# A change to a kernel

A Trainium2 kernel in Tile for eight cores. Each change is traced through the code before it is run; then its result is given, and at the end why.

## The inputs

From the reference program:

~~~python
D_MODEL = 1024
BATCH = 1
SEQ = 512
DEPTH = 2
MEM_LEN = 256
HEAD_DIM = 64
DA_HEADS = 4
DA_V_DIM = 2 * HEAD_DIM
GQ_HEADS = 8
GQ_KV_HEADS = 2
GQ_REP = GQ_HEADS // GQ_KV_HEADS
MX_HEADS = 4
MX_HEAD_DIM = 128
BRANCH_W = 512
N_BRANCHES = 3
GRID_W = 64
ROPE_THETA = 10000.0
Q_BLOCK = 128
NORM_EPS = 1e-6
N_GROUPS = 4
EXPERTS_PER_GROUP = 8
N_EXPERTS = N_GROUPS * EXPERTS_PER_GROUP
TOP_K = 2
D_EXPERT = 512
MOE_BLOCK = 128
IN_WIDTHS = (DA_HEADS * 2 * HEAD_DIM,
             DA_HEADS * 2 * HEAD_DIM,
             DA_HEADS * DA_V_DIM,
             GQ_HEADS * HEAD_DIM,
             GQ_KV_HEADS * HEAD_DIM,
             GQ_KV_HEADS * HEAD_DIM,
             MX_HEADS * MX_HEAD_DIM,
             N_BRANCHES * D_MODEL)
D_IN = sum(IN_WIDTHS)
kernel_name = 'hybrid_diffattn_axialgqa_memxattn_hiermoe'
F32 = jnp.float32
_drawn_inputs = setup_float32
def setup_float32(seed: int = 0) -> dict:
    key = jax.random.key(0)
    ks = jax.random.split(key, 32)
    def nrm(k, shape, scale):
        return jax.random.normal(k, shape, F32) * scale
    def gain(k, shape):
        return 1.0 + 0.02 * jax.random.normal(k, shape, F32)
    D = D_MODEL
    return {
        'x': nrm(ks[0], (BATCH, SEQ, D), 1.0),
        'mem': nrm(ks[1], (BATCH, MEM_LEN, D), 1.0),
        'mem_norm_g': gain(ks[2], (D,)),
        'w_mem_kv': nrm(ks[3], (D, 2 * MX_HEADS * MX_HEAD_DIM), D ** -0.5),
        'norm1_g': gain(ks[4], (DEPTH, D)),
        'w_in': nrm(ks[5], (DEPTH, D, D_IN), D ** -0.5),
        'lam_q1': nrm(ks[6], (DEPTH, HEAD_DIM), 0.1),
        'lam_k1': nrm(ks[7], (DEPTH, HEAD_DIM), 0.1),
        'lam_q2': nrm(ks[8], (DEPTH, HEAD_DIM), 0.1),
        'lam_k2': nrm(ks[9], (DEPTH, HEAD_DIM), 0.1),
        'subln_g': gain(ks[10], (DEPTH, DA_V_DIM)),
        'q_norm_g': gain(ks[11], (DEPTH, HEAD_DIM)),
        'k_norm_g': gain(ks[12], (DEPTH, HEAD_DIM)),
        'w_up_a': nrm(ks[13], (DEPTH, BRANCH_W, D), BRANCH_W ** -0.5),
        'w_up_b': nrm(ks[14], (DEPTH, BRANCH_W, D), BRANCH_W ** -0.5),
        'w_up_c': nrm(ks[15], (DEPTH, BRANCH_W, D), BRANCH_W ** -0.5),
        'w_out': nrm(ks[16], (DEPTH, D, D), D ** -0.5),
        'norm2_g': gain(ks[17], (DEPTH, D)),
        'w_router_group': nrm(ks[18], (DEPTH, D, N_GROUPS), D ** -0.5),
        'b_router_group': nrm(ks[19], (DEPTH, N_GROUPS), 0.01),
        'w_router_expert': nrm(ks[20], (DEPTH, D, N_EXPERTS), D ** -0.5),
        'b_router_expert': nrm(ks[21], (DEPTH, N_EXPERTS), 0.01),
        'w_exp_gate': nrm(ks[22], (DEPTH, N_EXPERTS, D, D_EXPERT), D ** -0.5),
        'w_exp_up': nrm(ks[23], (DEPTH, N_EXPERTS, D, D_EXPERT), D ** -0.5),
        'w_exp_down': nrm(ks[24], (DEPTH, N_EXPERTS, D_EXPERT, D), D_EXPERT ** -0.5),
        'final_norm_g': gain(ks[25], (D,)),
    }
def setup_float32(seed=0):
    import zlib
    import numpy as np
    out = dict(_drawn_inputs(seed))
    spreads = {}
    factors = {'mem_norm_g': 4.774,
     'q_norm_g': 5.048,
     'k_norm_g': 5.954,
     'b_router_group': 4.12,
     'b_router_expert': 3.202,
     'final_norm_g': 7.845,
     'lam_q2': 4.334,
     'subln_g': 2.837}
    for name, (base, spread) in spreads.items():
        noise = np.random.default_rng([zlib.crc32(name.encode()), seed]).standard_normal(out[name].shape)
        drawn = base * np.exp(spread * noise) if base else spread * noise
        out[name] = __import__('jax').numpy.asarray(drawn.astype(out[name].dtype))
    for name, factor in factors.items():
        out[name] = (out[name] * factor).astype(out[name].dtype)
    return out
def setup_inputs():
    return {k: jnp.asarray(v).astype(jnp.bfloat16) for k, v in setup_float32(0).items()}
~~~

## The kernel

This version passes the check below. Parts that the changes do not touch are left out, as marked.

~~~python
import math
import numpy as np
import concourse.bass as bass
import concourse.tile as tile
from concourse import mybir
F16 = mybir.dt.float16
BF = mybir.dt.bfloat16
F32 = mybir.dt.float32
I32 = mybir.dt.int32
AF = mybir.ActivationFunctionType
ALU = mybir.AluOpType
AX = mybir.AxisListType
ET = mybir.EngineType
RG = [list(range(8))]
EPS = 1e-6
ALL = (ET.Pool, ET.Activation, ET.PE, ET.DVE, ET.SP)
def input_shard_spec():
    return {"x": (None, ("core_a", "core_b", "hbm"), None)}
def _tables():
    tok = 4 * np.arange(128)[:, None] + np.arange(4)[None, :]
    inv1 = 10000.0 ** (-np.arange(0, 64, 2) / 64.0)
    a1 = tok[:, :, None] * inv1
    inv2 = 10000.0 ** (-np.arange(0, 32, 2) / 32.0)
    a2 = np.concatenate([(tok // 64)[:, :, None] * inv2, (tok % 64)[:, :, None] * inv2], -1)
    def blocks(a):
        c, s = np.cos(a), np.sin(a)
        return np.stack([np.concatenate([c, c], -1), np.concatenate([-s, s], -1)], 1)
    return np.ascontiguousarray(np.stack([blocks(a1), blocks(a2)])).astype(np.float16)
def kernel(tc, ins, outs):
    nc = tc.nc
    PE, V, A, G, SP = nc.tensor, nc.vector, nc.scalar, nc.gpsimd, nc.sync
    DEP = mybir.DependencyInfo(mybir.DependencyClass.Sync, mybir.DependencyReason.DATA)
    def after(a, b):
        tc.add_manual_dep(a.ins, b.ins.name, DEP, reason="gate")
# ... lines 35 to 66 left out
    small[:, 0:16] = np.tile(64.0 + 128.0 * np.arange(4), 4)[None, :]
    small[:, 16:21] = np.arange(5)
    d_small = nc.inline_tensor(small, "small")
    with (
        tc.sbuf_pool(name="cp", bufs=1) as cp,
        tc.sbuf_pool(name="wp", bufs=1) as wp,
        tc.sbuf_pool(name="sp", bufs=1) as sb,
# ... lines 74 to 76 left out
    ):
        def ps32(name="ps", shape=(128, 512)):
            return psp.tile(list(shape), F32, name=name, tag="ps")
        def ps16(name="pt", shape=(128, 1024)):
            return psp.tile(list(shape), F16, name=name, tag="ps")
        def S(shape, dt, name, tag=None):
            return sb.tile(shape, dt, name=name, tag=tag or name)
        recent = []
        def load(out, in_, gate=None, deep=3):
            m = SP.dma_start(out=out, in_=in_)
            if gate is not None:
                after(m, gate)
            if len(recent) >= deep:
                after(m, recent[-deep])
            recent.append(m)
            return m
        xb = S([64, 1024], BF, "xb", "mp")
        SP.dma_start(out=xb[:], in_=ins["x"][0])
        c_all = cp.tile([128, 768], F16, name="c_all")
        SP.dma_start(out=c_all[:], in_=d_cst[:, :])
        idn = c_all[:, 0:128]
        upp = c_all[:, 128:256]
        sel_r = c_all[:, 256:512].rearrange("p (t s) -> p t s", t=4)
        iota = c_all[:, 512:640]
        ones = c_all[:, 640:768]
        graw = cp.tile([42, 128], BF, name="graw")
        A.dma_start(out=graw[0:16, :], in_=ins["norm1_g"][:, :].rearrange("l (k p) -> (l k) p", p=128))
        A.dma_start(out=graw[16:32, :], in_=ins["norm2_g"][:, :].rearrange("l (k p) -> (l k) p", p=128))
        A.dma_start(out=graw[32:40, :], in_=ins["mem_norm_g"][:].rearrange("(k p) -> k p", p=128))
        A.dma_start(out=graw[40:42, :], in_=ins["subln_g"][:, :])
        w4 = wp.tile([128, 8, 512], BF, name="w4")
        wg = wp.tile([128, 8, 384], BF, name="wg")
        wup = wp.tile([128, 12, 128], BF, name="wup")
        wo = wp.tile([128, 1024], BF, name="wo")
        xg_ = wp.tile([128, 4, 8, 512], BF, name="w_eg")
        xu_ = wp.tile([128, 4, 8, 512], BF, name="w_eu")
        xd_ = wp.tile([128, 4, 4, 1024], BF, name="w_ed")
        def w_in(l):
            return ins["w_in"][l].rearrange("(k p) c -> p k c", p=128)
        def load_qkv(l, half=None, gate=None, deep=3):
            for kh in (range(2) if half is None else (half,)):
                for lo, n, off in ((0, 128, sp_q), (128, 64, sp_ka), (192, 64, sp_kb), (256, 64, sp_va), (320, 64, sp_vb)):
                    load(w4[:, 4 * kh:4 * kh + 4, lo:lo + n], w_in(l)[:, 4 * kh:4 * kh + 4, bass.ds(off, n)], gate, deep)
        def load_cq(l, gate=None):
            load(w4[:, :, 384:512], w_in(l)[:, :, bass.ds(sp_pair * 128 + 2304, 128)], gate)
        def load_gates(l, gate=None):
            v = ins["w_in"][l].rearrange("(k p) c -> p k c", p=128)
            for b in range(3):
                load(wg[:, :, 128 * b:128 * b + 128], v[:, :, bass.ds(sp_pid * 128 + 2816 + 1024 * b, 128)], gate)
        def load_mid(l, gate=None):
            for b, nm in enumerate(("w_up_a", "w_up_b", "w_up_c")):
                load(wup[:, 4 * b:4 * b + 4, :], ins[nm][l].rearrange("(f p) c -> p f c", p=128)[:, :, bass.ds(sp_pid * 128, 128)], gate)
            load(wo[:], ins["w_out"][l, bass.ds(sp_pid * 128, 128), :], gate)
        def expert_loads(l):
            for nms in (("w_exp_gate", "w_exp_up"), ("w_exp_down",)):
                for j in range(4):
                    for nm in nms:
                        dst = dict(w_exp_gate=xg_, w_exp_up=xu_, w_exp_down=xd_)[nm]
                        vw = ins[nm][l, bass.ds(sp_pid + 8 * j, 1)].rearrange("o (k p) c -> p (o k) c", p=128)
                        n = vw.shape[1] // 4
                        for h in range(4):
                            yield dst[:, j, n * h:n * h + n, :], vw[:, n * h:n * h + n, :]
        queues = [expert_loads(l) for l in range(2)]
        def load_exp(l, n, gate=None):
            for _ in range(n):
                nxt = next(queues[l], None)
                if nxt:
                    load(nxt[0], nxt[1], gate, 5)
        memb = xd_[:, 3, 0:2, :]
        wmk = xd_[:, 3, 2:4, :].rearrange("p a (b c) -> p (a b) c", c=256)
        tyt = cp.tile([128, 16], F32, name="tyt")
        tR = cp.tile([128, 2, 4, 64], F16, name="tR")
        gqk = cp.tile([128, 2, 2, 64], BF, name="gqk")
        SP.dma_start(out=gqk[:, :, 0], in_=ins["q_norm_g"][:, :].partition_broadcast(128))
        SP.dma_start(out=gqk[:, :, 1], in_=ins["k_norm_g"][:, :].partition_broadcast(128))
        load(memb, ins["mem"][0].rearrange("(t p) d -> p t d", p=128), None, 99)
        load_qkv(0, 0, None, 99)
        lamv = S([128, 4, 2, 64], BF, "lamv", "y16b")
        wr_raw = S([128, 2, 8, 36], BF, "wr_raw", "gy")
        brow = cp.tile([64, 2, 36], BF, name="brow")
        sml = cp.tile([128, 24], F32, name="sml")
        g2r = cp.tile([64, 1024], BF, name="g2r")
        def rest_loads(gate):
            after(SP.dma_start(out=tyt[:], in_=d_ty[bass.ds(sp_gqa, 1)].rearrange("o p c -> p (o c)")), gate)
            SP.dma_start(out=tR[:], in_=d_rope[bass.ds(sp_gqa, 1)].rearrange("o p s t e -> p (o s) t e"))
            load_cq(0, gate)
            wmv_ = ins["w_mem_kv"][:, :].rearrange("(k p) c -> p k c", p=128)
            load(wmk[:, :, 0:128], wmv_[:, :, bass.ds(sp_pair * 128, 128)], gate)
            load(wmk[:, :, 128:256], wmv_[:, :, bass.ds(sp_pair * 128 + 512, 128)], gate)
            load_gates(0)
            for i, nm in enumerate(("lam_q1", "lam_k1", "lam_q2", "lam_k2")):
                SP.dma_start(out=lamv[:, i], in_=ins[nm][:, :].partition_broadcast(128))
            load_mid(0)
            SP.dma_start(out=g2r[:], in_=ins["norm2_g"][0].partition_broadcast(64))
            load_exp(0, 12)
            for l in range(2):
                SP.dma_start(out=wr_raw[:, l, :, 0:4], in_=ins["w_router_group"][l].rearrange("(k p) c -> p k c", p=128))
                SP.dma_start(out=wr_raw[:, l, :, 4:36], in_=ins["w_router_expert"][l].rearrange("(k p) c -> p k c", p=128))
            SP.dma_start(out=brow[:, :, 0:4], in_=ins["b_router_group"][:, :].partition_broadcast(64))
            SP.dma_start(out=brow[:, :, 4:36], in_=ins["b_router_expert"][:, :].partition_broadcast(64))
            SP.dma_start(out=sml[:], in_=d_small[:, :])
        mhalf = cp.tile([128, 8], F32, name="mhalf")
        V.memset(mhalf[:], -0.5)
        junk = cp.tile([128, 8], F16, name="junk")
        A.activation(out=junk[:], in_=mhalf[:], func=AF.Square)
        x16f = cp.tile([128, 1024], F16, name="x16")
        V.memset(x16f[64:128, :], 0.0)
        x16 = x16f[0:64, :]
        V.tensor_copy(out=x16, in_=xb[:])
        gcol = cp.tile([128, 42], F32, name="gcol")
        def gains():
            ps = ps32("psg")
            PE.matmul(ps[:, 0:42], lhsT=graw[:], rhs=idn[0:42, 0:42], start=True, stop=True)
            V.tensor_copy(out=gcol[:], in_=ps[:, 0:42])
        def warm(n):
            ps = ps32("psw")
            for _ in range(n):
                PE.matmul(ps[:], lhsT=idn, rhs=c_all[:, 0:512], start=True, stop=True)
        def rstd_of(ss, n, cols, scale, nm):
            ms = S([n, cols], F32, "ms" + nm)
            V.tensor_scalar(out=ms[:], in0=ss, scalar1=scale, scalar2=EPS, op0=ALU.mult, op1=ALU.add)
            r = S([n, cols], F32, "rs" + nm)
            G.tensor_tensor(out=r[:], in0=ms[:], in1=mhalf[0:n, 0:cols], op=ALU.pow)
            return r
        def x_rstd(srcs, copy=False):
            ss = S([64, 2], F32, "ss")
            for h in range(2):
                sq = S([64, 512], F16, f"sq{h}", ("sqh", "ptm_")[h])
                if h and not copy:
                    V.scalar_tensor_tensor(out=sq[:], in0=srcs[h], scalar=1.0, in1=srcs[h], op0=ALU.mult, op1=ALU.mult, accum_out=ss[:, h:h + 1])
                    continue
                A.activation(out=sq[:], in_=srcs[h], func=AF.Square, accum_out=ss[:, h:h + 1])
            if copy:
                V.tensor_copy(out=x16[:, 0:512], in_=srcs[0])
            st = S([64, 1], F32, "st")
            V.tensor_scalar(out=st[:], in0=ss[:, 0:1], scalar1=1024.0 * EPS, scalar2=None, op0=ALU.add)
            ms = S([64, 1], F32, "msx")
            V.tensor_scalar(out=ms[:], in0=ss[:, 1:2], scalar1=st[:], scalar2=1.0 / 1024, op0=ALU.add, op1=ALU.mult)
            r = S([64, 1], F32, "rsx")
            G.tensor_tensor(out=r[:], in0=ms[:], in1=mhalf[0:64, 0:1], op=ALU.pow)
            if copy:
                V.tensor_copy(out=x16[:, 512:1024], in_=srcs[1])
            return r
        gsub, wr, mco = {}, {}, {}
        tB = cp.tile([128, 2, 4, 4, 64], F16, name="tB")
        def prep_rope(l):
            if l == 0:
                V.tensor_scalar(out=gqk[:], in0=gqk[:], scalar1=tyt[:, 0:1], scalar2=tyt[:, 1:2], op0=ALU.mult, op1=ALU.add)
            t = tB
            for b in range(4):
                gv = gqk[:, l, b // 2]
                V.tensor_tensor(out=t[:, 0, :, b], in0=tR[:, 0], in1=gv.unsqueeze(1).to_broadcast([128, 4, 64]), op=ALU.mult)
                for h in range(2):
                    V.tensor_tensor(out=t[:, 1, :, b, 32 * h:32 * h + 32], in0=tR[:, 1, :, 32 * h:32 * h + 32],
                                    in1=gv[:, 32 - 32 * h:64 - 32 * h].unsqueeze(1).to_broadcast([128, 4, 32]), op=ALU.mult)
        def prep_lam():
            lp = S([128, 2, 2, 64], F32, "lp", "dgm")
            for i in range(2):
                V.tensor_tensor(out=lp[:, i], in0=lamv[:, 2 * i], in1=lamv[:, 2 * i + 1], op=ALU.mult)
            ls = cp.tile([128, 2, 2], F32, name="ls")
            V.reduce_sum(out=ls[:], in_=lp[:], axis=AX.X)
            A.activation(out=ls[:], in_=ls[:], func=AF.Exp)
            for l in range(2):
                li = 0.8 - 0.6 * math.exp(-0.3 * l)
                t = cp.tile([128, 1], F32, name=f"nlam{l}")
                V.tensor_tensor(out=t[:], in0=ls[:, 1, l:l + 1], in1=ls[:, 0, l:l + 1], op=ALU.subtract)
                V.tensor_scalar(out=t[:], in0=t[:], scalar1=-li, scalar2=None, op0=ALU.add)
                m = cp.tile([128, 4], F32, name=f"mco{l}")
                V.scalar_tensor_tensor(out=m[:], in0=tyt[:, 10:14], scalar=t[:], in1=tyt[:, 6:10], op0=ALU.mult, op1=ALU.add)
                mco[l] = m
                g_ = cp.tile([128, 1], F32, name=f"gsub{l}")
                V.tensor_scalar(out=g_[:], in0=gcol[:, 40 + l:41 + l], scalar1=1.0 - li, scalar2=tyt[:, 1:2], op0=ALU.mult, op1=ALU.mult)
                V.tensor_tensor(out=g_[:], in0=g_[:], in1=tyt[:, 0:1], op=ALU.add)
                gsub[l] = g_
        bias = cp.tile([64, 2, 36], F32, name="bias")
        def prep_router():
            for l in range(2):
                w_ = cp.tile([128, 8, 36], F16, name=f"wr{l}")
                gl = gcol[:, 16 + 8 * l:24 + 8 * l]
                V.tensor_tensor(out=w_[:, :, 0:4], in0=wr_raw[:, l, :, 0:4], in1=gl.unsqueeze(2).to_broadcast([128, 8, 4]), op=ALU.mult)
                for j in range(4):
                    V.tensor_tensor(out=w_[:, :, 4:36].rearrange("p k (c j) -> p k c j", j=4)[:, :, :, j],
                                    in0=wr_raw[:, l, :, 4 + 8 * j:12 + 8 * j],
                                    in1=gl.unsqueeze(2).to_broadcast([128, 8, 8]), op=ALU.mult)
                wr[l] = w_
            V.tensor_copy(out=bias[:, :, 0:4], in_=brow[:, :, 0:4])
            for l in range(2):
                V.tensor_copy(out=bias[:, l, 4:36].rearrange("p (c j) -> p c j", j=4),
                              in_=brow[:, l, 4:36].rearrange("p (j c) -> p c j", j=4))
        v_sb = cp.tile([128, 4, 129], F16, name="v_sb")
        V.memset(v_sb[:, :, 128:129], 1.0)
        mv_sb = cp.tile([128, 2, 128], F16, name="mv_sb")
        mkT = cp.tile([128, 256], F16, name="mkT")
        cq_ = cp.tile([128, 2, 6], F32, name="cumq")
        V.memset(cq_[:], 0.0)
        mhz = cp.tile([128, 1], F32, name="mhz")
        V.memset(mhz[:], 0.0)
        zero = cp.tile([128, 1], F16, name="zero")
        V.memset(zero[:], 0.0)
        sqr = cp.tile([128, 2, 3, 65], BF, name="sqr")
        V.memset(sqr[:, :, :, 64:65], EPS)
        qz = cp.tile([128, 2, 512], F16, name="qz")
# ... lines 279 to 281 left out
        def h_send(l, get_r):
            dg = S([64, 64], F16, "dg")
            hT = [S([128, 8, 64, 4], F16, f"hT{h}", f"hx{h}") for h in range(2)]
            with tc.collective(replica_groups=RG, shared_outs=[hT[0][:], hT[1][:]], sems=2) as cc:
                r = get_r()
                V.tensor_scalar(out=dg[:], in0=idn[0:64, 0:64], scalar1=r[:], scalar2=None, op0=ALU.mult)
                for h in range(2):
                    ps = ps32("psh", (128, 4, 64))
                    for k in range(4):
                        PE.matmul(ps[:, k], lhsT=x16[:, 512 * h + 128 * k:512 * h + 128 * k + 128], rhs=dg[:], start=True, stop=True)
                    msg = S([128, 64, 4], F16, f"hmsg{h}", ("cqs", "om")[h])
                    m = V.tensor_tensor(out=msg[:], in0=ps[:].rearrange("p k t -> p t k"),
                                    in1=gcol[:, 8 * l + 4 * h:8 * l + 4 * h + 4].unsqueeze(1).to_broadcast([128, 64, 4]), op=ALU.mult)
                    cc.remote_dma_broadcast_einops(hT[h][:], msg[:], remote_sem=cc.sems[h], repeat="R p t k -> S p R t k")
                    if l == 0 and h == 1:
                        load_qkv(0, 1, m, 99)
                if l:
                    warm(5)
                else:
                    for _ in range(2):
                        mark["mT"] = next(mem_steps)
                for h in range(2):
                    cc.wait_inc(cc.sems[h], 16, acquire=[hT[h][:]])
            return [t[:].rearrange("p r (u t) k -> p t (r u) k", t=4) for t in hT]
        def mem_norm():
            ss = cp.tile([128, 2], F32, name="mss")
            sq = S([128, 1024], F16, "msq", "mp")
            A.activation(out=sq[:], in_=memb[:, 0], func=AF.Square, accum_out=ss[:, 0:1])
            sq = S([128, 1024], F16, "msq1", "t1")
            V.scalar_tensor_tensor(out=sq[:], in0=memb[:, 1], scalar=1.0, in1=memb[:, 1], op0=ALU.mult, op1=ALU.mult, accum_out=ss[:, 1:2])
            r = rstd_of(ss[:], 128, 2, 1.0 / 1024, "mem")
            yield
            dm = S([128, 2, 128], F16, "dm", "mn")
            for t in range(2):
                V.tensor_scalar(out=dm[:, t], in0=idn, scalar1=r[:, t:t + 1], scalar2=None, op0=ALU.mult)
            mT = S([128, 8, 256], F16, "mT", "y16a")
            for k2 in range(4):
                ps = ps32("psm", (128, 2, 256))
                for kk in range(2):
                    k = 2 * k2 + kk
                    for t in range(2):
                        m = PE.matmul(ps[:, kk, 128 * t:128 * t + 128], lhsT=memb[:, t, 128 * k:128 * k + 128],
                                  rhs=dm[:, t], start=True, stop=True)
                        mark.setdefault("memn", m)
                if k2 % 2:
                    V.tensor_tensor(out=mT[:, 2 * k2:2 * k2 + 2], in0=ps[:],
                                    in1=gcol[:, 32 + 2 * k2:34 + 2 * k2].unsqueeze(2).to_broadcast([128, 2, 256]), op=ALU.mult)
                else:
                    for kk in range(2):
                        A.activation(out=mT[:, 2 * k2 + kk], in_=ps[:, kk], func=AF.Copy, scale=gcol[:, 32 + 2 * k2 + kk:33 + 2 * k2 + kk])
            yield mT
        def mem_kv(mT):
            ps = ps32("psk")
            for k in range(8):
                PE.matmul(ps[:, 0:256], lhsT=wmk[:, k, 0:128], rhs=mT[:, k], start=(k == 0), stop=(k == 7))
            A.copy(out=mkT[:], in_=ps[:, 0:256])
            ps = ps32("psv")
            for t in range(2):
                for k in range(8):
                    PE.matmul(ps[:, 128 * t:128 * t + 128], lhsT=mT[:, k, 128 * t:128 * t + 128], rhs=wmk[:, k, 128:256],
                              start=(k == 0), stop=(k == 7))
            V.tensor_copy(out=mv_sb[:], in_=ps[:, 0:256].rearrange("p (t e) -> p t e", t=2))
        mem_steps = mem_norm()
        def attention(l, hT):
            oT = [S([128, 8, 256], F16, f"oT{b}", ("xa0", "xa1", "oT2")[b]) for b in range(3)]
            rp = [S([128, 2, 1024], F16, f"rq{h}") for h in range(2)]
            with tc.collective(replica_groups=RG, shared_outs=[t[:] for t in oT + rp], sems=5) as cc:
                pss = attend(l, hT, oT, rp, cc)
            return lambda: sum_finish(pss, rp, ((0, 1), (2, 3)))
        def attend(l, hT, oT, rp, cc):
            raw = S([128, 4, 4, 64], F16, "raw", "sel")
            t1 = S([128, 4, 4, 64], F16, "t1")
# ... lines 354 to 362 left out
            def proj_c(kh):
                for k in range(4):
                    PE.matmul(pc[:, 0:256], lhsT=w4[:, 4 * kh + k, 384:512], rhs=hT[kh][:, bass.ds(pe_hf * 2, 2), :, k],
                              start=(kh == 0 and k == 0), stop=(kh == 1 and k == 3))
            if l == 0:
                mT = mark["mT"]
                rest_loads(mark["memn"])
                prep_rope(0)
            for kh in range(2):
                if kh == 1:
                    if l == 0:
                        prep_lam()
                    pc = ps32("pc")
                    proj_c(0)
                    proj_c(1)
                    A.copy(out=qTm[:], in_=pc[:, 0:256])
                for j in range(4):
                    for k in range(4):
                        m = PE.matmul(pj[j][:, 0:384], lhsT=hT[kh][:, j, :, k], rhs=w4[:, 4 * kh + k, 0:384],
                                      start=(kh == 0 and k == 0), stop=(kh == 1 and k == 3))
                        if j == 0 and k == 0:
                            mark["proj", l, kh] = m
            def k_pow(j):
                G.tensor_tensor(out=rr[:, j, 2:3], in0=ssr[:, j, 2:3], in1=tyt[:, 2:3], op=ALU.pow)
            def q_pow(pr):
                G.tensor_tensor(out=rr[:, 2 * pr:2 * pr + 2, 0:2], in0=ssr[:, 2 * pr:2 * pr + 2, 0:2],
                                in1=tyt[:, 2:6].rearrange("p (a b) -> p a b", a=2), op=ALU.pow)
            def k_diag(j):
                V.tensor_scalar(out=dk[:, j], in0=idn, scalar1=rr[:, j, 2:3], scalar2=None, op0=ALU.mult)
            def q_diag(j):
                for i in range(2):
                    A.activation(out=dq[:, i, j], in_=idn, func=AF.Copy, scale=rr[:, j, i:i + 1])
            def ropes(j):
                V.tensor_tensor(out=t1[:, j], in0=raw[:, j], in1=tB[:, 0, j], op=ALU.mult)
                V.tensor_tensor(out=t2[:, j].rearrange("p b (h e) -> p b h e", h=2),
                                in0=raw[:, j].rearrange("p b (h e) -> p b h e", h=2)[:, :, ::-1, :],
                                in1=tB[:, 1, j].rearrange("p b (h e) -> p b h e", h=2), op=ALU.mult)
            def square(j):
                A.activation(out=sqr[:, j % 2, :, 0:64], in_=raw[:, j, 0:3], func=AF.Square, scale=0.125)
            for j in range(4):
                A.copy(out=raw[:, j], in_=pj[j][:, 0:256].rearrange("p (b e) -> p b e", b=4))
                if j:
                    square(j - 1)
                    V.reduce_sum(out=ssr[:, j - 1], in_=sqr[:, (j - 1) % 2], axis=AX.X)
                    k_pow(j - 1)
                    if j == 2:
                        q_pow(0)
                ropes(j)
                if j >= 2:
                    k_diag(j - 2)
            square(3)
            V.reduce_sum(out=ssr[:, 3], in_=sqr[:, 1], axis=AX.X)
            k_pow(3)
            q_pow(1)
            k_diag(2)
            for j in range(4):
                A.copy(out=v_sb[:, j, 0:128], in_=pj[j][:, 256:384])
                if j < 2:
                    q_diag(j)
            tg = S([128, 3, 512], F16, "tg")
            gps = {}
            def gates():
                for b in (2, 0, 1):
                    gps[0] = psq.tile([128, 512], F32, name="psgt", tag="gt")
                    for kh in range(2):
                        for k in range(4):
                            PE.matmul(gps[0][:], lhsT=wg[:, 4 * kh + k, 128 * b:128 * b + 128], rhs=hT[kh][:, :, :, k],
                                      start=(kh == 0 and k == 0), stop=(kh == 1 and k == 3))
                            if kh == 1 and k == 3:
                                A.activation(out=tg[:, b], in_=gps[0][:], func=AF.Tanh, scale=0.5)
                            yield
            gate_steps = gates()
            def fill(n):
                for _ in range(n):
                    next(gate_steps, None)
            om = S([128, 3, 256], F16, "om")
            def mem_scores():
                ps = ps32("pss")
                for q in range(2):
                    PE.matmul(ps[:, 256 * q:256 * q + 256], lhsT=qTm[:, 128 * q:128 * q + 128], rhs=mkT[:], start=True, stop=True)
                return ps
            def mem_max(ps):
                nm = S([128, 2], F32, "nmm")
                V.tensor_reduce(out=nm[:], in_=ps[:].rearrange("p (q m) -> p q m", q=2), axis=AX.X, op=ALU.max, negate=True)
                V.tensor_scalar(out=nm[:], in0=nm[:], scalar1=128.0 ** -0.5, scalar2=None, op0=ALU.mult)
                return nm
            pm_ = S([128, 2, 256], F16, "pm_", "ptm_")
            sm_ = S([128, 2], F32, "smm")
            def mem_exp(ps, nm):
                for q in range(2):
                    A.activation(out=pm_[:, q], in_=ps[:, 256 * q:256 * q + 256], func=AF.Exp, bias=nm[:, q:q + 1],
                                 scale=128.0 ** -0.5, accum_out=sm_[:, q:q + 1])
            def mem_scale():
                V.reciprocal(out=sm_[:], in_=sm_[:])
                G.tensor_tensor(out=pm_[:], in0=pm_[:], in1=sm_[:].unsqueeze(2).to_broadcast([128, 2, 256]), op=ALU.mult)
            pmT = S([128, 2, 256], F16, "pmT", "sqh")
            def mem_tr():
                px = ps16("pxm")
                for kt in range(2):
                    for q in range(2):
                        PE.transpose(px[:, 256 * kt + 128 * q:256 * kt + 128 * q + 128], pm_[:, q, 128 * kt:128 * kt + 128], idn)
                V.tensor_copy(out=pmT[:].rearrange("p a b -> p (a b)"), in_=px[:, 0:512])
            def mem_out():
                ps = ps32("pso")
                for kt in range(2):
                    PE.matmul(ps[:, 0:256], lhsT=mv_sb[:, kt], rhs=pmT[:, kt], start=(kt == 0), stop=(kt == 1))
                A.copy(out=om[:, 2], in_=ps[:, 0:256])
                cc.remote_dma_broadcast_einops(oT[2][:], om[:, 2], remote_sem=cc.sems[2], repeat="R p q -> S p R q")
            kT = S([128, 512], F16, "kT")
            def tr_q(pr):
                px = ps32("ptq")
                for q in range(2):
                    for i in range(2):
                        for n, t in enumerate((t1, t2)):
                            PE.matmul(px[64 * i:64 * i + 64, 128 * q:128 * q + 128], lhsT=t[:, 2 * pr + q, i], rhs=dq[:, i, 2 * pr + q],
                                      start=(n == 0), stop=(n == 1))
                if pr:
                    A.mul(out=qz[0:64, 0, 256 * pr:256 * pr + 256], in_=px[0:64, 0:256], mul=0.125)
                else:
                    V.tensor_scalar(out=qz[0:64, 0, 256 * pr:256 * pr + 256], in0=px[0:64, 0:256], scalar1=0.125, scalar2=None, op0=ALU.mult)
                A.mul(out=qz[64:128, 1, 256 * pr:256 * pr + 256], in_=px[64:128, 0:256], mul=0.125)
            def tr_k(pr):
                px = ps32("ptk")
                for q in range(2):
                    for i, t in enumerate((t1, t2)):
                        PE.matmul(px[:, 128 * q:128 * q + 128], lhsT=t[:, 2 * pr + q, 2:4].rearrange("p a e -> p (a e)"), rhs=dk[:, 2 * pr + q],
                                  start=(i == 0), stop=(i == 1))
                A.copy(out=kT[:, 256 * pr:256 * pr + 256], in_=px[:, 0:256])
            PT = [S([128, 2, 4, 256], F16, f"PT{h}", f"y16{'ab'[h]}") for h in range(2)]
            nm = S([128, 4, 2], F32, "nm")
            co = S([128, 4, 4], F32, "co")
            O = {}
            def score(hf, i):
                for j in (2 * hf, 2 * hf + 1):
                    ps = ps32("pss")
                    PE.matmul(ps[:], lhsT=qz[:, i, 128 * j:128 * j + 128], rhs=kT[:], start=True, stop=True)
                    n_ = nm[:, j, i:i + 1]
                    V.tensor_reduce(out=n_, in_=ps[:], axis=AX.X, op=ALU.max, negate=True)
                    if hf == 0 and i == 0:
                        A.activation(out=dq[:, i, j], in_=idn, func=AF.Copy, scale=n_)
                    else:
                        G.tensor_tensor(out=dq[:, i, j], in0=idn, in1=n_.to_broadcast([128, 128]), op=ALU.mult)
            def probs(hf, i):
                for kp in range(2):
                    ps = ps32("pst", (128, 2, 256))
                    for kk in range(2):
                        kt = 2 * kp + kk
                        PE.matmul(ps[:, kk], lhsT=kT[:, 128 * kt:128 * kt + 128], rhs=qz[:, i, 256 * hf:256 * hf + 256], start=True, stop=False)
                        PE.matmul(ps[:, kk], lhsT=ones, rhs=dq[:, i, 2 * hf:2 * hf + 2].rearrange("p j q -> p (j q)"), start=False, stop=True)
                    A.activation(out=PT[hf][:, i, 2 * kp:2 * kp + 2], in_=ps[:], func=AF.Exp)
# ... lines 513 to 516 left out
            def pv(hf, i):
                for jj in range(2):
                    j = 2 * hf + jj
                    if i == 0:
                        O[j] = ps32("pO")
                    for kt in range(4):
                        PE.matmul(O[j][:, 129 * i:129 * i + 129], lhsT=PT[hf][:, i, kt, 128 * jj:128 * jj + 128], rhs=v_sb[:, kt],
                                  start=(kt == 0), stop=(kt == 3))
            def fin(hf):
# ... lines 526 to 534 left out
                tm = S([128, 2, 2, 128], F32, "tm", "sel")
                for n, j in enumerate(js):
                    V.tensor_tensor(out=tm[:, n].rearrange("p i (s e) -> p i s e", s=2), in0=Os[n][:, :, 0:128].rearrange("p i (s e) -> p i s e", s=2),
                                    in1=cs[:, n].unsqueeze(3).to_broadcast([128, 2, 2, 64]), op=ALU.mult)
                jk = S([128, 128], F16, "jk", "cqs")
                for n, j in enumerate(js):
                    V.tensor_tensor(out=oa[:, j], in0=tm[:, n, 0], in1=tm[:, n, 1], op=ALU.add)
                    A.activation(out=jk[:], in_=oa[:, j], func=AF.Square, accum_out=ssa[:, j:j + 1])
                s_ = ssa[:, 2 * hf:2 * hf + 2]
                r_ = rsa[:, 2 * hf:2 * hf + 2]
                V.tensor_scalar(out=s_, in0=s_, scalar1=1.0 / 128, scalar2=EPS, op0=ALU.mult, op1=ALU.add)
                G.tensor_tensor(out=r_, in0=s_, in1=tyt[:, 14:15].to_broadcast([128, 2]), op=ALU.pow)
            def fin3(hf):
                V.tensor_scalar(out=ot[:, 2 * hf], in0=oa[:, 2 * hf], scalar1=rsa[:, 2 * hf:2 * hf + 1], scalar2=None, op0=ALU.mult)
                A.activation(out=ot[:, 2 * hf + 1], in_=oa[:, 2 * hf + 1], func=AF.Copy, scale=rsa[:, 2 * hf + 1:2 * hf + 2])
            def finish(pr):
                px = ps16("pto")
                for q in range(2):
                    PE.transpose(px[:, 128 * q:128 * q + 128], ot[:, 2 * pr + q], idn)
                V.tensor_scalar(out=om[:, pr], in0=px[:, 0:256], scalar1=gsub[l][:], scalar2=None, op0=ALU.mult)
                cc.remote_dma_broadcast_einops(oT[pr][:], om[:, pr], remote_sem=cc.sems[pr], repeat="R p q -> S p R q")
# ... lines 556 to 558 left out
            def up(pr, gy):
                ps = ps32("psu")
                for b in range(2):
                    for f in range(4):
                        m = PE.matmul(ps[:, 256 * b:256 * b + 256], lhsT=wup[:, 4 * b + f], rhs=oT[pr][:, 4 * b + f, :], start=(f == 0), stop=(f == 3))
                mark["up", l, pr] = m
                V.scalar_tensor_tensor(out=gy[:], in0=tg[:, 0:2, 256 * pr:256 * pr + 256], scalar=1.0,
                                       in1=ps[:].rearrange("p (b q) -> p b q", b=2), op0=ALU.add, op1=ALU.mult)
                V.tensor_tensor(out=gy[:, 0], in0=gy[:, 0], in1=gy[:, 1], op=ALU.add)
                V.tensor_tensor(out=mn[:, 256 * pr:256 * pr + 256], in0=gy[:, 0], in1=mp[:, 256 * pr:256 * pr + 256], op=ALU.add)
            def wout(pr):
                for t in range(2):
                    for h in range(2):
                        ps = ps32("psw_")
                        m = PE.matmul(ps[:], lhsT=mn[:, 256 * pr + 128 * t:256 * pr + 128 * t + 128], rhs=wo[:, 512 * h:512 * h + 512],
                                      start=True, stop=True)
                        o = ys[pr][:, t, 512 * h:512 * h + 512]
                        if h == 0:
                            V.tensor_scalar(out=o, in0=ps[:], scalar1=0.5, scalar2=None, op0=ALU.mult)
                        else:
                            A.mul(out=o, in_=ps[:], mul=0.5)
                mark["wout", l, pr] = m
                cc.remote_dma_broadcast_einops(rp[pr][:], ys[pr][:], remote_sem=cc.sems[3 + pr], rearrange="R (S u) t d -> S (R u) t d")
            if l == 0:
                mem_kv(mT)
            else:
                load_exp(1, 24, mark["proj", 1, 0])
            ps_m = mem_scores()
            fill(8)
            tr_k(0)
            tr_q(0)
            nm_m = mem_max(ps_m)
            k_diag(3)
            tr_k(1)
            q_diag(2)
            q_diag(3)
            score(0, 0)
            tr_q(1)
            mem_exp(ps_m, nm_m)
            score(0, 1)
            fill(2)
            score(1, 0)
            probs(0, 0)
            score(1, 1)
            mem_scale()
            probs(0, 1)
            pv(0, 0)
            probs(1, 0)
            pv(0, 1)
            mem_tr()
            probs(1, 1)
            fin(0)
            pv(1, 0)
            mem_out()
            fill(2)
            fin3(0)
            finish(0)
            pv(1, 1)
            fin(1)
            fill(6)
            fin3(1)
            finish(1)
            fill(6)
            if l == 0:
                prep_rope(1)
                prep_router()
            cc.wait_inc(cc.sems[2], 16, acquire=[oT[2][:]])
            ps = ps32("psu")
            for f in range(4):
                PE.matmul(ps[:], lhsT=wup[:, 8 + f], rhs=oT[2][:, 2 * f:2 * f + 2, :], start=(f == 0), stop=(f == 3))
            V.scalar_tensor_tensor(out=mp[:], in0=tg[:, 2], scalar=1.0, in1=ps[:], op0=ALU.add, op1=ALU.mult)
            gy = [S([128, 2, 256], F16, "gy"), S([128, 2, 256], F16, "gy1", "t2")]
# ... lines 631 to 641 left out
        def sum_start():
            pss = [ps32("psx") for h in range(2)]
            for h in range(2):
                PE.matmul(pss[h][0:64, :], lhsT=idn[:, 0:64], rhs=x16f[:, 512 * h:512 * h + 512], start=True, stop=False)
            return pss
        def sum_finish(pss, rp, pieces):
            for i, ts in enumerate(pieces):
                for h in range(2):
                    for t in ts:
                        mark["sum"] = PE.matmul(pss[h][0:64, :], lhsT=sel_r[:, t], rhs=rp[t // 2][:, t % 2, 512 * h:512 * h + 512],
                                  start=False, stop=(t == 3))
            out = [p[0:64, :] for p in pss]
            return x_rstd(out, copy=True)
        def reduce_into_x(produce, y, pieces):
            rp = [S([128, 2, 1024], F16, f"rp{h}", f"hx{h}") for h in range(2)]
            with tc.collective(replica_groups=RG, shared_outs=[rp[0][:], rp[1][:]], sems=len(pieces)) as cc:
                for i, ts in enumerate(pieces):
                    produce(ts)
                    cc.remote_dma_broadcast_einops(at(rp, ts), at(y, ts), remote_sem=cc.sems[i], rearrange="R (S u) t d -> S (R u) t d")
                pss = sum_start()
                for i, ts in enumerate(pieces):
                    cc.wait_inc(cc.sems[i], 16, acquire=[at(rp, ts)])
            return lambda: sum_finish(pss, rp, pieces)
        def moe(l, get_r):
# ... lines 666 to 738 left out
            def onehot(out, p, w):
                shp = [128, 4, p.shape[2], w]
                return V.tensor_tensor(out=out, in0=iota[:, 0:w].unsqueeze(1).unsqueeze(1).to_broadcast(shp),
                                       in1=p.unsqueeze(3).to_broadcast(shp), op=ALU.is_equal)
            def onehots():
                for i in range(2):
                    onehot(sel[:, :, i].rearrange("p t (c s) -> p t c s", c=2), pos[:, :, 2 * i:2 * i + 2], 64)
# ... lines 746 to 784 left out
            def gather(sl, xo):
                for kk in range(2):
                    ps = ps32("psga", (128, 4, 128))
                    for k in range(4):
                        for t in range(4):
                            m = PE.matmul(ps[:, k], lhsT=xa[kk][:, t, 128 * k:128 * k + 128], rhs=sl[:, t], start=(t == 0), stop=(t == 3))
                    (V.tensor_copy if kk else A.copy)(out=xo[:, 4 * kk:4 * kk + 4], in_=ps[:])
                return m
# ... lines 793 to 818 left out
            def item_tr(hT5, ho):
                px = ps16("pst5")
                for f in range(4):
                    PE.transpose(px[:, 128 * f:128 * f + 128], hT5[:, 128 * f:128 * f + 128], idn)
                A.copy(out=ho, in_=px[:, 0:512].rearrange("p (f s) -> p f s", f=4))
            def item_down(j, hi, yo, h):
                ps = ps32("psd5")
                for f in range(4):
                    PE.matmul(ps[:], lhsT=hi[:, f], rhs=xd_[:, bass.ds(j, 1), f, 512 * h:512 * h + 512].rearrange("p o c -> p (o c)"),
                              start=(f == 0), stop=(f == 3))
                A.copy(out=yo[:, 512 * h:512 * h + 512], in_=ps[:])
            def combine_tr(sw, co):
                px = ps16("psct")
                for t in range(4):
                    PE.transpose(px[:, 128 * t:128 * t + 128], sw[:, t], idn)
                A.copy(out=co, in_=px[:, 0:512])
# ... lines 835 to 869 left out
            for p_ in range(2):
                V.tensor_tensor(out=selw[:, :, p_].rearrange("p t (c s) -> p t c s", c=2),
                                    in0=sel[:, :, p_].rearrange("p t (c s) -> p t c s", c=2),
                                    in1=wc[:, :, 2 * p_:2 * p_ + 2].unsqueeze(3).to_broadcast([128, 4, 2, 64]), op=ALU.mult)
            mark["exp", l, 2] = gate_up(2)
            hi5 = S([128, 4, 128], BF, "hi5", "om")
            item_tr(ht5[:], hi5[:])
            mark["exp", l, 3] = gate_up(3)
            cmb = S([128, 3, 512], F16, "cmb", "t1")
            for p_ in (2, 0, 1):
                combine_tr(selw[:, :, p_], cmb[:, p_])
            ysl = S([128, 3, 1024], BF, "ysl", "oT2")
            for h in range(2):
                item_down(jr, hi5[:], ysl[:, 2], h)
                for p_ in range(2):
                    ps = ps32("psdn")
                    for f in range(4):
                        for jj in range(2):
                            m = PE.matmul(ps[64 * jj:64 * jj + 64, :], lhsT=hid[:, 2 * p_ + jj, f],
                                          rhs=xd_[:, 2 * p_ + jj, f, 512 * h:512 * h + 512], start=(f == 0), stop=(f == 3))
                    (V.tensor_copy if p_ else A.copy)(out=ysl[:, p_, 512 * h:512 * h + 512], in_=ps[:])
                mark["down", l, h] = m
            extras()
# ... lines 893 to 897 left out
            def produce(ts):
                for t in ts:
                    for h in range(2):
                        ps = ps32("pscb")
                        for p_ in (2, 0, 1):
                            PE.matmul(ps[:], lhsT=cmb[:, p_, 128 * t:128 * t + 128], rhs=ysl[:, p_, 512 * h:512 * h + 512],
                                      start=(p_ == 2), stop=(p_ == 1))
                        o = ys[t // 2][:, t % 2, 512 * h:512 * h + 512]
                        V.tensor_tensor(out=o, in0=o, in1=ps[:], op=ALU.add)
            return reduce_into_x(produce, ys, ((0, 1), (2,), (3,)))
        gains()
        hT = h_send(0, lambda: x_rstd([xb[:, 0:512], xb[:, 512:1024]]))
        for l in range(2):
            r = attention(l, hT)
            r = moe(l, r)
            if l == 0:
                load(g2r[:], ins["norm2_g"][1].partition_broadcast(64))
                hT = h_send(1, r)
        gfin = S([64, 1024], BF, "gfin", "t1")
        load(gfin[:], ins["final_norm_g"][:].partition_broadcast(64))
        xf = S([64, 1024], F16, "xf", "kT")
        ob = S([64, 1024], BF, "ob", "mp")
        oall = [S([128, 4, 512], BF, f"oall{h}", f"xa{h}") for h in range(2)]
        with tc.collective(replica_groups=RG, shared_outs=[oall[0][:], oall[1][:]], sems=2) as cc:
            r = r()
            for h in range(2):
                V.tensor_tensor(out=xf[:, 512 * h:512 * h + 512], in0=x16[:, 512 * h:512 * h + 512], in1=gfin[:, 512 * h:512 * h + 512], op=ALU.mult)
            for h in range(2):
                V.tensor_scalar(out=ob[:, 512 * h:512 * h + 512], in0=xf[:, 512 * h:512 * h + 512], scalar1=r[:], scalar2=None, op0=ALU.mult)
# ... lines 927 to 931 left out
        for h in range(2):
            SP.dma_start(out=ov[:, :, 512 * h:512 * h + 512], in_=oall[h][:])
~~~

## The check

Each version is built for the chip and then run in the instruction-level simulator with its race detector on. The run must end, and the outputs must be finite and agree with the reference within bounds. A version can fail by a data race, a semaphore race, a deadlock, NaN or inf, wrong values, a read of memory that it has not written, or a refusal by the build. The simulator fills memory that was never written with NaN and refuses most reads of bytes that still belong to an earlier tile. Tile gives a tile its slot at its first write; tiles of one tag take their slots in the order in which the code first writes them, while other ready work may be reordered; a deadlock over slots is found when the kernel is built.

## Change 1, to the kernel above

~~~diff
--- before.py
+++ after.py
@@ -99,11 +99,13 @@
         sel_r = c_all[:, 256:512].rearrange("p (t s) -> p t s", t=4)
         iota = c_all[:, 512:640]
         ones = c_all[:, 640:768]
-        graw = cp.tile([42, 128], BF, name="graw")
-        A.dma_start(out=graw[0:16, :], in_=ins["norm1_g"][:, :].rearrange("l (k p) -> (l k) p", p=128))
-        A.dma_start(out=graw[16:32, :], in_=ins["norm2_g"][:, :].rearrange("l (k p) -> (l k) p", p=128))
-        A.dma_start(out=graw[32:40, :], in_=ins["mem_norm_g"][:].rearrange("(k p) -> k p", p=128))
-        A.dma_start(out=graw[40:42, :], in_=ins["subln_g"][:, :])
+        mhalf = cp.tile([128, 8], F32, name="mhalf")
+        V.memset(mhalf[:], -0.5)
+        junk = cp.tile([128, 8], F16, name="junk")
+        A.activation(out=junk[:], in_=mhalf[:], func=AF.Square)
+        graw = [cp.tile([n, 128], BF, name=f"graw{i}") for i, n in enumerate((24, 18))]
+        A.dma_start(out=graw[0][0:16, :], in_=ins["norm1_g"][:, :].rearrange("l (k p) -> (l k) p", p=128))
+        A.dma_start(out=graw[0][16:24, :], in_=ins["mem_norm_g"][:].rearrange("(k p) -> k p", p=128))
         w4 = wp.tile([128, 8, 512], BF, name="w4")
         wg = wp.tile([128, 8, 384], BF, name="wg")
         wup = wp.tile([128, 12, 128], BF, name="wup")
@@ -157,6 +159,8 @@
         sml = cp.tile([128, 24], F32, name="sml")
         g2r = cp.tile([64, 1024], BF, name="g2r")
         def rest_loads(gate):
+            SP.dma_start(out=graw[1][0:16, :], in_=ins["norm2_g"][:, :].rearrange("l (k p) -> (l k) p", p=128))
+            SP.dma_start(out=graw[1][16:18, :], in_=ins["subln_g"][:, :])
             after(SP.dma_start(out=tyt[:], in_=d_ty[bass.ds(sp_gqa, 1)].rearrange("o p c -> p (o c)")), gate)
             SP.dma_start(out=tR[:], in_=d_rope[bass.ds(sp_gqa, 1)].rearrange("o p s t e -> p (o s) t e"))
             load_cq(0, gate)
@@ -175,19 +179,15 @@
             SP.dma_start(out=brow[:, :, 0:4], in_=ins["b_router_group"][:, :].partition_broadcast(64))
             SP.dma_start(out=brow[:, :, 4:36], in_=ins["b_router_expert"][:, :].partition_broadcast(64))
             SP.dma_start(out=sml[:], in_=d_small[:, :])
-        mhalf = cp.tile([128, 8], F32, name="mhalf")
-        V.memset(mhalf[:], -0.5)
-        junk = cp.tile([128, 8], F16, name="junk")
-        A.activation(out=junk[:], in_=mhalf[:], func=AF.Square)
         x16f = cp.tile([128, 1024], F16, name="x16")
         V.memset(x16f[64:128, :], 0.0)
         x16 = x16f[0:64, :]
-        V.tensor_copy(out=x16, in_=xb[:])
         gcol = cp.tile([128, 42], F32, name="gcol")
-        def gains():
+        def gains(i):
+            n = (24, 18)[i]
             ps = ps32("psg")
-            PE.matmul(ps[:, 0:42], lhsT=graw[:], rhs=idn[0:42, 0:42], start=True, stop=True)
-            V.tensor_copy(out=gcol[:], in_=ps[:, 0:42])
+            PE.matmul(ps[:, 0:n], lhsT=graw[i][:], rhs=idn[0:n, 0:n], start=True, stop=True)
+            V.tensor_copy(out=gcol[:, 24 * i:24 * i + n], in_=ps[:, 0:n])
         def warm(n):
             ps = ps32("psw")
             for _ in range(n):
@@ -210,6 +210,9 @@
                 V.tensor_copy(out=x16[:, 0:512], in_=srcs[0])
             st = S([64, 1], F32, "st")
             V.tensor_scalar(out=st[:], in0=ss[:, 0:1], scalar1=1024.0 * EPS, scalar2=None, op0=ALU.add)
+            if not copy:
+                gains(0)
+                V.tensor_copy(out=x16, in_=xb[:])
             ms = S([64, 1], F32, "msx")
             V.tensor_scalar(out=ms[:], in0=ss[:, 1:2], scalar1=st[:], scalar2=1.0 / 1024, op0=ALU.add, op1=ALU.mult)
             r = S([64, 1], F32, "rsx")
@@ -252,7 +255,7 @@
         def prep_router():
             for l in range(2):
                 w_ = cp.tile([128, 8, 36], F16, name=f"wr{l}")
-                gl = gcol[:, 16 + 8 * l:24 + 8 * l]
+                gl = gcol[:, 24 + 8 * l:32 + 8 * l]
                 V.tensor_tensor(out=w_[:, :, 0:4], in0=wr_raw[:, l, :, 0:4], in1=gl.unsqueeze(2).to_broadcast([128, 8, 4]), op=ALU.mult)
                 for j in range(4):
                     V.tensor_tensor(out=w_[:, :, 4:36].rearrange("p k (c j) -> p k c j", j=4)[:, :, :, j],
@@ -325,22 +328,25 @@
                         mark.setdefault("memn", m)
                 if k2 % 2:
                     V.tensor_tensor(out=mT[:, 2 * k2:2 * k2 + 2], in0=ps[:],
-                                    in1=gcol[:, 32 + 2 * k2:34 + 2 * k2].unsqueeze(2).to_broadcast([128, 2, 256]), op=ALU.mult)
+                                    in1=gcol[:, 16 + 2 * k2:18 + 2 * k2].unsqueeze(2).to_broadcast([128, 2, 256]), op=ALU.mult)
                 else:
                     for kk in range(2):
-                        A.activation(out=mT[:, 2 * k2 + kk], in_=ps[:, kk], func=AF.Copy, scale=gcol[:, 32 + 2 * k2 + kk:33 + 2 * k2 + kk])
+                        A.activation(out=mT[:, 2 * k2 + kk], in_=ps[:, kk], func=AF.Copy, scale=gcol[:, 16 + 2 * k2 + kk:17 + 2 * k2 + kk])
             yield mT
         def mem_kv(mT):
             ps = ps32("psk")
             for k in range(8):
                 PE.matmul(ps[:, 0:256], lhsT=wmk[:, k, 0:128], rhs=mT[:, k], start=(k == 0), stop=(k == 7))
-            A.copy(out=mkT[:], in_=ps[:, 0:256])
+            ps_k = ps
             ps = ps32("psv")
             for t in range(2):
                 for k in range(8):
                     PE.matmul(ps[:, 128 * t:128 * t + 128], lhsT=mT[:, k, 128 * t:128 * t + 128], rhs=wmk[:, k, 128:256],
                               start=(k == 0), stop=(k == 7))
+            yield
+            A.copy(out=mkT[:], in_=ps_k[:, 0:256])
             V.tensor_copy(out=mv_sb[:], in_=ps[:, 0:256].rearrange("p (t e) -> p t e", t=2))
+            yield
         mem_steps = mem_norm()
         def attention(l, hT):
             oT = [S([128, 8, 256], F16, f"oT{b}", ("xa0", "xa1", "oT2")[b]) for b in range(3)]
@@ -370,8 +376,6 @@
                 prep_rope(0)
             for kh in range(2):
                 if kh == 1:
-                    if l == 0:
-                        prep_lam()
                     pc = ps32("pc")
                     proj_c(0)
                     proj_c(1)
@@ -397,6 +401,9 @@
                 V.tensor_tensor(out=t2[:, j].rearrange("p b (h e) -> p b h e", h=2),
                                 in0=raw[:, j].rearrange("p b (h e) -> p b h e", h=2)[:, :, ::-1, :],
                                 in1=tB[:, 1, j].rearrange("p b (h e) -> p b h e", h=2), op=ALU.mult)
+            if l == 0:
+                kv_steps = mem_kv(mT)
+                next(kv_steps)
             def square(j):
                 A.activation(out=sqr[:, j % 2, :, 0:64], in_=raw[:, j, 0:3], func=AF.Square, scale=0.125)
             for j in range(4):
@@ -412,6 +419,8 @@
                     k_diag(j - 2)
             square(3)
             V.reduce_sum(out=ssr[:, 3], in_=sqr[:, 1], axis=AX.X)
+            if l == 0:
+                next(kv_steps)
             k_pow(3)
             q_pow(1)
             k_diag(2)
@@ -579,17 +588,16 @@
                             A.mul(out=o, in_=ps[:], mul=0.5)
                 mark["wout", l, pr] = m
                 cc.remote_dma_broadcast_einops(rp[pr][:], ys[pr][:], remote_sem=cc.sems[3 + pr], rearrange="R (S u) t d -> S (R u) t d")
-            if l == 0:
-                mem_kv(mT)
-            else:
+            if l:
                 load_exp(1, 24, mark["proj", 1, 0])
-            ps_m = mem_scores()
-            fill(8)
+            if l:
+                fill(8)
             tr_k(0)
             tr_q(0)
-            nm_m = mem_max(ps_m)
+            ps_m = mem_scores()
             k_diag(3)
             tr_k(1)
+            nm_m = mem_max(ps_m)
             q_diag(2)
             q_diag(3)
             score(0, 0)
@@ -600,6 +608,9 @@
             score(1, 0)
             probs(0, 0)
             score(1, 1)
+            if l == 0:
+                gains(1)
+                prep_lam()
             mem_scale()
             probs(0, 1)
             pv(0, 0)
@@ -905,7 +916,6 @@
                         o = ys[t // 2][:, t % 2, 512 * h:512 * h + 512]
                         V.tensor_tensor(out=o, in0=o, in1=ps[:], op=ALU.add)
             return reduce_into_x(produce, ys, ((0, 1), (2,), (3,)))
-        gains()
         hT = h_send(0, lambda: x_rstd([xb[:, 0:512], xb[:, 512:1024]]))
         for l in range(2):
             r = attention(l, hT)
~~~

### Trace

1. Hunks in order.
 - Setup: `mhalf` and `junk` move up; `graw` becomes two tiles of 24 and 18 rows; the Activation queue loads only norm1 and mem_norm.
 - `rest_loads`: two SP DMAs fill `graw[1]` (norm2, subln).
 - `gains(i)`: matmul of K=24 or 18, writing `gcol[:, 24*i:24*i+n]`; the early `x16` copy goes.
 - `x_rstd`: for `not copy`, `gains(0)` and the `x16` copy are called.
 - `prep_router`, `mem_norm`: `gcol` indices shift.
 - `mem_kv` becomes a generator with two yields; PSUM tiles `psk`, `psv` (tag "ps").
 - `attend`: `prep_lam` leaves the kh loop; `kv_steps` is stepped before the `j` loop and after `square(3)`.
 - Schedule: `mem_kv` call removed; `fill(8)` now under `if l:`; `mem_scores` and `mem_max` move later; `gains(1)` and `prep_lam()` come after `score(1, 1)` at l=0.
 - The top-level `gains()` is removed.

2. `gcol` layout. Old columns: norm1 0:16, norm2 16:32, mem_norm 32:40, subln 40:42. New: `graw[0]` rows 0:16 norm1 and 16:24 mem_norm go to columns 0:24; `graw[1]` rows 0:16 norm2 and 16:18 subln go to 24:42. Readers: h_send uses `8*l+4*h` (0..15). mem_norm at k2=0 uses 16:18, at k2=3 22:24. prep_router uses 24:32 and 32:40. prep_lam uses 40+l. All match. Every row of both `graw` tiles has a DMA, so neither matmul reads an unwritten row. Any `gcol` use in the omitted moe lines is unseen.

3. Is `gcol` written before each read? In h_send, `r = get_r()` runs `gains(0)` before `msg` is formed, and the mem steps come after that. `gains(1)` is traced before `prep_lam`, and `prep_router` comes at the end of the attention. `graw[1]` is loaded in `rest_loads`, traced earlier at l=0, on DMAs with no gate. Ordered by data dependence in each case.

4. `x16` and `xb`. The copy `V.tensor_copy(out=x16, in_=xb[:])` is inside `x_rstd`, before the matmuls with `lhsT=x16[...]`. `xb` has tag "mp"; the next holder `msq` is first written in `mem_norm`, after the last read of `xb`. `x16f[64:128]` keeps its memset. The pow reads `mhalf`, whose memset moved earlier. No stale read here.

5. PSUM slots around `kv_steps`. Pool sizes stand in omitted lines. At the first `next`, `pj[0..3]` are live and `pc` is released by `A.copy(out=qTm[:], in_=pc[:, 0:256])`, already traced. `psk` and `psv` make six held tiles, seven with `pc` not yet drained. No further "ps" tile is written until `tr_k(0)`. The second `next` drains both, and the `v_sb` copies drain `pj`. With six or more "ps" slots no cycle forms; with fewer it could, and the count is not printed. PSUM has 8 banks, one of which at least serves "gt".

6. `mem_kv` content. `ps_k = ps` keeps the first tile before `ps` is rebound. The two `next` calls reach both yields, so `mkT` and `mv_sb` are written before `mem_scores` (now after `tr_q(0)`) and `mem_out`. `mT` (tag "y16a") is read before `PT[0]` takes that tag in `probs(0, 0)`. `wmk` is loaded in `rest_loads`, traced earlier.

7. `prep_lam` at its later place. `lamv` has tag "y16b", and so does `PT[1]`. Could `PT[1]` be written first? Order: `score(1, 1)`, `gains(1)`, `prep_lam()`, `mem_scale`, `probs(0, 1)` (which writes `PT[0]`), `pv(0, 0)`, `probs(1, 0)` (first write of `PT[1]`). `lamv` is read before. `mco[0]` and `gsub[0]` are made before `fin(0)` and `finish(0)`. In the old code `prep_lam` ran after the omitted block at the head of `attend`, so that block cannot need them at l=0. `lp` shares tag "dgm" with an unseen holder; nothing printed conflicts.

8. Gate steps. `for b in (2, 0, 1):` with `for kh in range(2)` and `for k in range(4)` yields 3 × 8 = 24 times, one matmul a step. The Tanh write `A.activation(out=tg[:, b], ...)` occurs at steps 8 (b=2), 16 (b=0) and 24 (b=1).
 Old fills: 8 + 2 + 2 + 6 + 6 = 24, exactly the whole generator. New at l=1: the same 24. New at l=0: `fill(8)` is skipped by `if l:`, leaving 2 + 2 + 6 + 6 = 16.

9. Does anything replace those eight at l=0? The diff adds no other `fill` or `next(gate_steps`. Running l=0 by hand: after `score(0, 1)` step 2; after `mem_out` 4; after `fin(1)` 10, so step 8 has written `tg[:, 2]`; after `finish(1)` 16, so `tg[:, 0]` is written. The generator is then suspended just before the b=1 allocation. `tg[:, 1]` has no writer. The omitted lines near the end of `attend` are not shown; the passing count of exactly 24 leaves no work for a further fill there.

10. Who reads `tg[:, 1]`? The last combine `V.scalar_tensor_tensor(out=mp[:], in0=tg[:, 2], ...)` is fine, since `tg[:, 2]` was written at step 8. `up` has `in0=tg[:, 0:2, 256 * pr:256 * pr + 256]`, which covers b=1. `tg` is a single tile with a slot already given by the first Tanh write, so the tile itself is valid, and the b=1 third was never written. Nothing printed before l=0 uses tag "tg", so those bytes are fresh and not leftovers of another tile.

11. Consequence: the simulator fills never-written memory with NaN. `(tg + 1) * ps` gives NaN in `gy[:, 1]`; then `V.tensor_tensor(out=gy[:, 0], in0=gy[:, 0], in1=gy[:, 1], op=ALU.add)` carries it into `mn`, then through `wout` into `ys`, the broadcast `rp` and the residual. This holds on every schedule, because no instruction produces the value.

12. Other places: `mem_max` after `tr_k(1)` only lengthens the hold on `ps_m`, released by `mem_exp` before `score(0, 1)`. New operands are legal: the tensor_copy into `gcol` has a single PSUM input, and the Pool gets no PSUM operand. The `wait_inc` calls and their semaphores are unchanged.

13. Weighing: the gcol shift, the tag reuse and the moved reads close. The slot count at `psk`/`psv` is a weak, unseen risk. The certain fault is the missing eight gate steps of layer 0: `up` should read the unwritten `tg[:, 1]`. Its origin is an unwritten read; since the bytes are fresh and NaN-filled, it is expected to show as NaN on the way to the output. A hidden fill in the omitted lines is the only thing that could save it.

Verdict before the run: it produces NaN or inf (chance of passing: 7 in 100).

### Result

The version read memory that it had not written, or went out of bounds.

~~~text
concourse.bass_interp.WorkerFailure: Worker process crashed during simulation: 1 (exit code 1), 2 (exit code 1), 3 (exit code 1), 6 (exit code 1), 7 (exit code 1), 8 (exit code 1)
Worker 1 raised RuntimeError: Attempt to read data for sbuf tensor tg_436 (id: 69) accessed memory that's partially uninitialized
(The other workers' errors are in this exception's `raised`, and on stderr.)
~~~

## Trying a fix

Steps 8 to 11 found this. The message's sbuf tensor tg_436 (id 69), partially uninitialized in worker 1, is their `tg`: sixteen of 24 gate steps ran at layer 0, leaving `tg[:, 1]` unwritten when `up` read it. Eight more steps must be supplied there.

~~~diff
--- before.py
+++ after.py
@@ -612,4 +612,5 @@
                 gains(1)
                 prep_lam()
+                fill(8)
             mem_scale()
             probs(0, 1)
~~~

Layer 0 now takes 2 + 8 + 2 + 6 + 6 = 24 steps, so all three thirds of `tg` are written before `up`. After `score(1, 1)` the count is ten, as in the passing kernel, and layer 1 is untouched. The gate tiles have their own tag "gt", so the "ps" count does not grow. The build already accepted the seven "ps" tiles of step 5. What remains is a fault past the first `up`, such as a left-out reader of `gcol` in `moe`. Chance of passing: 87 in 100.

The patched version passed the check.

The run confirms that eight more layer-0 steps close the fault and that the moved code around them passes; the patched version was not run on a chip. The patch cures: `tg[:, 1]` is now computed. It keeps the change's removal of the early `fill(8)`, as the steps come after `prep_lam()`. The forecast's "before `up`" rests on left-out calls. A larger last `fill` would be another place.

## Why change 1 failed

The check's text decides the case: a version fails by a read of memory that it has not written. A slot given at the first write makes a tile valid, but each slice that is read still needs a writer. Before the change, fills of 8 + 2 + 2 + 6 + 6 ran all 24 steps in both layers.

A chip would be harmed (not run): the code never computes the b=1 gate in layer 0, so `up` would multiply by whatever those SBUF bytes hold.

The trace in hindsight. The cause was right; the way it shows was not. Steps 8 to 10 decided it, and their numbers hold when recounted. Steps 11 and 13 are false where they carry a NaN on towards the output: the simulator refused the read of `tg_436`, so no NaN travelled on. Step 13 had itself called the origin "an unwritten read". Step 9 rested on left-out lines for a hidden fill, and step 10 on the unprinted calls of `up`; the result settles that no fill there completes the tile. Step 5 left the "ps" slot count open; the patched version keeps that code and passed, so no slot deadlock arises there. Step 12 is false where it says that the later `mem_max` "only lengthens the hold on `ps_m`": `mem_scores` now comes after `tr_q(0)` while `mem_exp`, the last reader, keeps its place, so in code order the hold is shorter; the verdict does not rest on it.

To carry over. When a change skips or moves calls that advance a generator, recount the steps for each layer against its yields, and check that each slice the generator writes is reached before the first read that covers that slice.
